# A change to a kernel

A Trainium2 kernel in raw Bass. Each change is traced through the code before it is run; then its result is given, and at the end why.

## The inputs

From the reference program:

~~~python
D_MODEL = 1024
BATCH = 1
SEQ = 512
DEPTH = 2
N_MIXERS = 2
PLE_DIM = 256
CONV_DIM = D_MODEL
CONV_WIDTH = 31
HEAD_DIM = 64
HEADS_PER_GROUP = 8
DILATION_GROUPS = ((128, 1), (512, 4), (2048, 16))
N_GROUPS = len(DILATION_GROUPS)
QKV_DIM = N_GROUPS * HEADS_PER_GROUP * HEAD_DIM
ATTN_OUT_DIM = HEADS_PER_GROUP * HEAD_DIM
BLOCK = 128
ROPE_THETA = 500000.0
ROT_DIM = HEAD_DIM // 4
EPS = 1e-6
NEG_INF = -1e30
N_CONV_LAYERS = (DEPTH + 1) // 2
N_ATTN_LAYERS = DEPTH // 2
OUT_SCALE = (2.0 * DEPTH) ** -0.5
PLE_SCALE = 0.5
DEPTH_2 = 1
CHUNK = 64
ATT_HEADS = 8
ATT_KV_HEADS = 2
ATT_HEAD_DIM = 64
IDX_HEADS = 8
IDX_HEAD_DIM = 64
TOPK_MAX = 256
Q_BLOCK = 128
MLSTM_HEADS = 4
MLSTM_QK_DIM = 64
MLSTM_V_DIM = 128
CONV_WIDTH_2 = 4
MIX_A = ATT_HEADS * ATT_HEAD_DIM
MIX_B = MLSTM_HEADS * MLSTM_V_DIM
D_FF = 2816
D_IN = sum(SPLIT_WIDTHS)
_drawn_inputs = setup_inputs
def setup_inputs(seed=0):
    out = dict(first_inputs(seed))
    for name, value in second_inputs(seed + 1).items():
        if name != "x":
            out[name + "_2"] = value
    return out
def setup_inputs(seed=0):
    import zlib
    import numpy as np
    out = dict(_drawn_inputs(seed))
    spreads = {}
    factors = {'norm_g': 7.191,
     'conv_dw_b': 5.406,
     'conv_ln_g': 8.0,
     'conv_ln_b': 8.0,
     'attn_q_norm': 8.0,
     'attn_k_norm': 8.0,
     'ple_norm_g': 33.731,
     'ffn1_norm_2': 5.276,
     'mix_norm_2': 3.849,
     'q_norm_2': 94.389,
     'k_norm_2': 92.637,
     'idx_k_norm_2': 112.232,
     'conv_b_2': 28.871,
     'b_i_2': 200.0,
     'b_f_2': 39.472,
     'm_head_norm_2': 64.0,
     'ffn2_norm_2': 23.702}
    for name, (base, spread) in spreads.items():
        noise = np.random.default_rng([zlib.crc32(name.encode()), seed]).standard_normal(out[name].shape)
        drawn = base * np.exp(spread * noise) if base else spread * noise
        out[name] = __import__('jax').numpy.asarray(drawn.astype(out[name].dtype))
    for name, factor in factors.items():
        out[name] = (out[name] * factor).astype(out[name].dtype)
    return out
~~~

## The kernel

This version passes the check below. Parts that the changes do not touch are left out, as marked.

~~~python
from collections import defaultdict
from contextlib import ExitStack, contextmanager
import numpy as np
import concourse.bass as bass
from concourse import mybir
P = 128
S = 512
D = 1024
KC = D // P
RING = 4
AHEAD = 3
EPS = 1e-6
NEG = -1e30
TAKEN = -3e38
CONV_W = 31
D_FF = 2816
FF = D_FF // P
HEAD = 64
# ... lines 19 to 43 left out
READS = (8, 8, 8, 8, 40, 4, 8, FF, 8, 28, 16, 4, 8, FF, 8)
TILES = (32, 4, 8, 8, 40, 4, 8, 2 * FF, 24, 28, 16, 4, 8, 2 * FF, 24)
TILES0 = [sum(TILES[:n]) for n in range(15)]
READ0 = [4 + sum(READS[:n]) for n in range(15)]
# ... lines 48 to 59 left out
class Counts:
    def __init__(self):
        self.n, self.rate, self.i = defaultdict(int), {}, None
    def at(self, sem, off=0):
        v = self.n.get(sem, 0) + off
        if self.i is not None and self.rate.get(sem, 0):
            if v <= 0 and not isinstance(sem, str):
                raise ValueError(f"a wait in a loop against {v}: {sem.name}")
            return self.i * self.rate[sem] + v
        return v
    def up(self, sem, by=1):
        self.n[sem] = self.n.get(sem, 0) + by
        return self.at(sem)
    @contextmanager
    def repeat(self, eng, times, rates):
        before = dict(self.n)
        self.rate = rates
        with eng.Fori(0, times) as i:
            self.i = i
            yield i
        self.i = None
        made = {s: v - before.get(s, 0) for s, v in self.n.items() if v != before.get(s, 0)}
        if made != {s: r for s, r in rates.items() if r}:
            raise ValueError("rates: " + str({(s if isinstance(s, str) else s.name): r for s, r in made.items()}))
        for s, r in made.items():
            self.n[s] = before.get(s, 0) + r * times
SLOTS = 10
QK_TILES = (0, 1, 3, 4, 5, 6)
V_TILES = (2, 7, 8)
SUM_SLOT = {t + 1: n for n, t in enumerate(QK_TILES)}
V_SLOT = {t + 1: g for g, t in enumerate(V_TILES)}
# ... lines 91 to 101 left out
FILL_NO = {u: n for n, u in enumerate(FILL)}
# ... lines 103 to 105 left out
BAND = [(HALF_BAND * b, min(HALF_BAND * b + HEAD, P)) for b in range(NQ)] + [(0, P)] * 2
BAND_AT = [HEAD * b for b in range(NQ)] + [NQ * HEAD, NQ * HEAD + P]
PT_COLUMNS = NQ * HEAD + 2 * P
TIMES = {"chunk": 4 * len(QK_TILES), "unit": 4 * UNITS, "step": 4 * (UNITS + 1)}
def build(nc, weights, x_in, ple_in, pos_in, params_in, consts_in, masks_in, out, spill):
    ctx = ExitStack()
    with ctx:
        def sb(name, shape, dt=F32):
            return ctx.enter_context(nc.sbuf_tensor(name, shape, dt))
        def sem(name):
            return ctx.enter_context(nc.semaphore(name))
        sb("edge", [P, LINE - LINE // 4])
        X = sb("X", [P, KC, S])
# ... lines 119 to 121 left out
        H_hi, H_lo = scope(("H_hi", [P, KC, S], F32R), ("H_lo", [P, KC, S], F32R))
        yb_hi, yb_lo, ds_P, ds_PT, ds_acc = scope(
            ("yb_hi", [P, 4, S], F32R), ("yb_lo", [P, 4, S], F32R), ("ds_P", [P, 2, S], F32), ("ds_PT", [P, 2, S], F32),
            ("ds_acc", [P, 9 * P], F32))
# ... lines 126 to 132 stand in the diff
        tmp = sb("tmp", [P, 2, S])
        var = sb("var", [P, S])
        r0 = sb("r0", [P, S])
        rs = sb("rs", [P, S])
        rx = sb("rx", [P, S])
        ps = ctx.enter_context(nc.psum_tensor("ps", [P, 8, S], F32))
# ... lines 139 to 145 left out
        with ExitStack() as s_first:
# ... lines 147 to 158 left out
            (at_raw, at_pair, at_near, at_far, at_T, at_SG, at_Sm, at_PT, at_Yh, at_Yl, at_V, at_st) = scope(
                ("at_raw", [P, 12, S], F32), ("at_pair", [P, 2, S], F32), ("at_near", [P, 4, S], F32), ("at_far", [P, 2 * P], F32),
# ... lines 161 to 163 left out
        mid_hi, mid_lo = scope(("mid_hi", [P, FF, S], F32R), ("mid_lo", [P, FF, S], F32R))
        m_hi, m_lo = scope(("m_hi", [P, KC, S], F32R), ("m_lo", [P, KC, S], F32R))
        with ExitStack() as s_mix:
# ... lines 167 to 173 left out
            with ExitStack() as s_ml:
                ml_U, ml_k, ml_m, ml_h, ml_EB, ml_cT = [s_ml.enter_context(nc.sbuf_tensor(n, sh, F32)) for n, sh in (
                    ("ml_U", [P, 12, S]), ("ml_k", [HEAD, MH, S]), ("ml_m", [HEAD, S]), ("ml_h", [P, S]),
# ... lines 177 to 182 left out
        landed = [sem(f"landed{i}") for i in range(RING)]
        x_loaded = [sem(f"x_loaded{q}") for q in range(4)]
        par_loaded, late_loaded, con_loaded, ple_loaded, mask_loaded, pos_loaded = (sem(n) for n in (
            "par_loaded", "late_loaded", "con_loaded", "ple_loaded", "mask_loaded", "pos_loaded"))
# ... lines 187 to 193 stand in the diff
        act_chain = sem("act_chain")
        dve_chain = sem("dve_chain")
        gated = sem("gated")
        sq_done = sem("sq_done")
# ... lines 198 to 217 left out
        pair_loaded = [sem(f"pair_loaded{i}") for i in range(2)]
        n_done = sem("n_done")
# ... lines 220 to 251 left out
        def begin(k, stage):
            k.n[tile_done], k.n[read_out] = TILES0[stage], READ0[stage]
        def stage_end(eng, own, k, stage):
# ... lines 255 to 261 stand in the diff
                return
            eng.drain().then_inc(ended[own], 1)
            k.up(ended[own])
# ... lines 265 to 267 left out
        def unit_home(a, u):
            if a == 3 and u % 3 == 2:
                return at_raw[:, 0:2, :].rearrange("p a s -> p (a s)")[:, 0:768]
            return at_Sm[:, (u % 3 if a == 3 else u % 2), :]
        def unit_rows(u):
            return slice(HEAD * (u % 2), HEAD * (u % 2) + HEAD), u // 2
# ... lines 274 to 306 left out
        def attention_over(k, chunk=(), unit=(), step=()):
            for kind, sems in (("chunk", chunk), ("unit", unit), ("step", step)):
                for s in sems:
                    k.n[s] = k.n.get(s, 0) + TIMES[kind]
# ... lines 311 to 314 left out
        def slot_bank(j):
            return 7 * (j % 2)
# ... lines 317 to 321 left out
        def _(sp):
            for u in range(RING):
                sp.dma_start(w_raw[:, u, :], weights[u]).then_inc(landed[u], 16)
            for q in range(2):
                sp.dma_start(pl_raw[:, 2 * q:2 * q + 2, :], ple_in[q]).then_inc(ple_loaded, 16)
            sp.dma_start(par[:, PARAMS["w_mq"]:NPARAM], params_in[:, PARAMS["w_mq"]:NPARAM]).then_inc(late_loaded, 16)
# ... lines 328 to 337 stand in the diff
                sp.dma_start(out[:, m:m + 1, :], X[:, m:m + 1, :]).then_inc(stored, 16)
# ... lines 339 to 356 stand in the diff
            k.up(x_summed)
            def link(instr):
                instr.then_inc(act_chain, 1)
                act.wait_ge(act_chain, k.up(act_chain))
            def copy(out_ap, in_ap):
                return act.activation(out_ap, in_ap, ACT.Copy)
            def prep():
                n = k.n.get("prep", 0)
                s = n % RING
# ... lines 366 to 372 stand in the diff
            def square(src):
                n = k.n.get(sq_done, 0)
                if n >= 2:
                    act.wait_ge(sq_used, k.at(sq_done, -1))
                act.activation(sq[:, n % 2, :], src, ACT.Square).then_inc(sq_done, 1)
                k.up(sq_done)
            def logs():
                act.preload_act_table_set("natural_log_exp_and_others")
            def guess(bank, scale, made=None, times=1):
                made = x_totalled if made is None else made
                act.wait_ge(made, k.up(made, times))
                if k.n.get(r0_done, 0):
                    act.wait_ge(rs_done, k.at(r0_done))
                link(act.activation(r0[:, :], ps[:, bank, :], ACT.Ln, bias=col("eps"), scale=scale))
                act.activation(r0[:, :], r0[:, :], ACT.Exp, scale=-0.5).then_inc(r0_done, 1)
                k.up(r0_done)
            def guess_var():
                act.wait_ge(var_done, k.up(var_done))
                link(act.activation(r0[:, :], var[:, :], ACT.Ln))
                act.activation(r0[:, :], r0[:, :], ACT.Exp, scale=-0.5).then_inc(r0_done, 1)
                k.up(r0_done)
            def square_x(m, n=1):
                act.wait_ge(x_summed, k.at(x_summed))
                if k.n.get(r0_done, 0):
# ... lines 397 to 401 left out
            def new_x(m, n, hi, gain, made):
                act.wait_ge(made, k.up(made))
                if hi is not None:
                    for j in range(m, m + n):
                        act.activation(hi[:, j, :], X[:, j, :], ACT.Copy, scale=col(gain, j)).then_inc(split_hi, 1)
                        k.up(split_hi)
                square_x(m, n)
            def split(dst, src_slot=None, src=None):
                act.wait_ge(tmp_done, k.up(tmp_done))
                copy(dst, tmp[:, src_slot, :] if src is None else src).then_inc(split_hi, 1)
# ... lines 412 to 439 left out
            def ffn_up():
                logs()
                guess(4, 1.0 / D)
                with k.repeat(act, FF // 2, {scaled: 2, tmp_done: 2, gated: 2, split_hi: 2, **prep_rates(4)}) as i:
                    for j in range(2):
# ... lines 445 to 450 left out
                        copy(chunk(mid_hi, 2 * i + j), tmp[:, j:j + 1, :]).then_inc(split_hi, 1)
# ... lines 452 to 474 left out
            copy(pl_hi[:, :, :], pl_raw[:, :, :]).then_inc(act_out, 1)
            k.up(act_out)
            k.up(dve_out)
            def conv_gate(c):
                act.wait_ge(tile_done, CONV_DONE["s", c])
# ... lines 480 to 482 left out
            for c in range(KC):
                prep()
                act.wait_ge(read_out, k.up(read_out))
                copy(cv_yh[:, c % 2, PAD:PAD + S], cv_a[:, c % 2, :]).then_inc(y_hi, 1)
# ... lines 487 to 489 left out
                for n, t in enumerate(DVE_TAPS[c][0:2]):
                    act.activation(cv_acc[:, n, t:S], cv_a[:, c % 2, 0:S - t], ACT.Copy if n else ACT.Identity,
                                   bias=0.0 if n else col("taps", 32 * c + CONV_W),
                                   scale=col("taps", 32 * c + CONV_W - 1 - t)).then_inc(taps_begun, 1)
# ... lines 494 to 498 left out
                act.wait_ge(tile_done, CONV_DONE["g", c])
# ... lines 500 to 507 left out
            def projected(t):
                act.wait_ge(tile_done, k.up(tile_done))
                for q in range(2):
# ... lines 511 to 513 left out
                    copy(dst, src).then_inc(read_out, 1)
# ... lines 515 to 524 left out
            for c in range(KC):
                act.wait_ge(n_done, k.up(n_done))
# ... lines 527 to 566 left out
            for c in range(5):
                a = c - 1
                for j in range(SLOTS):
# ... lines 570 to 574 left out
                    for step in ((1, 2) if c == 4 else (2, 1)):
                        if a < 0 or not 0 <= j - step < UNITS:
                            continue
                        if step == 2:
# ... lines 579 to 584 left out
                            copy(at_PT[:, u % 2, 0:NQ * HEAD].rearrange("p (b q) -> p b q", q=HEAD), bands[:, :, 0:HEAD])
                            copy(at_PT[:, u % 2, NQ * HEAD:PT_COLUMNS], turned[:, S:S + 2 * P]).then_inc(pt_done, 1)
# ... lines 587 to 591 left out
                    v = V_SLOT.get(j - 1) if c < 4 else None
                    if j == 0 and a >= 0:
                        v = GROUPS - 1
                    if v is not None:
                        pair = c if j else a
                        act.wait_ge(v_turned, GROUPS * pair + v + 1)
                        copy(at_V[:, 3 * (pair % 2) + v, :], ps[:, 1, :]).then_inc(v_copied, 1)
# ... lines 599 to 603 left out
                    if c < 4:
                        k.up(tile_done)
# ... lines 606 to 609 left out
                            k.up(gated)
                            logs()
                        elif j in V_TILES:
                            pass
# ... lines 614 to 622 stand in the diff
            begin(k, 5)
            act.dma_start(pl_P1[:, :, :], spill).then_inc(restored, 16)
            for m in range(4):
                new_x(2 * m, 2, G_hi, "ple_g1", read_out)
# ... lines 627 to 641 left out
            guess(4, 1.0 / D)
# ... lines 643 to 648 left out
            k.up(tile_done, RAW_TILES)
# ... lines 650 to 656 left out
            for t in range(13):
                if t == 2:
                    act.wait_ge(small_turned, 1)
                    act.activation(IW[:, :, 0:8], ps[:, 4, :].rearrange("p (b r) -> p b r", r=P)[:, :, 0:8],
                                   ACT.Copy, scale=(HEAD ** -0.5) * (8 ** -0.5)).then_inc(small_copied, 1)
# ... lines 662 to 672 left out
                if t == 10:
                    act.wait_ge(small_turned, 2)
                    copy(ml_cT[:, :, 0:4], ps[:, 4, 0:16].rearrange("p (b h) -> p b h", h=4)).then_inc(small_copied, 1)
                if t == 12:
                    act.wait_ge(v_turned, V0 + 1)
                    copy(ml_U[:, 4, :], ps[:, 5, :]).then_inc(v_copied, 1)
# ... lines 679 to 688 left out
                if t >= RAW_TILES:
# ... lines 690 to 693 left out
                    act.wait_ge(tile_done, k.up(tile_done))
                    copy(first_out(t), ps[:, bank_of(TILES0[9] + t), :]).then_inc(read_out, 1)
                    k.up(read_out)
                if 0 <= t - 4 < MH:
# ... lines 698 to 700 left out
                    copy(ml_k[:, h, :], ps[HEAD:P, 7, :]).then_inc(qk_copied, 1)
# ... lines 702 to 709 left out
            for s_ in range(15):
# ... lines 711 to 713 left out
                if s_ == 10:
                    act.wait_ge(v_turned, V0 + MH + 1)
                    copy(ds_kvi[:, 2, :], ps[:, 7, :]).then_inc(v_copied, 1)
                if s_ < 3:
                    act.wait_ge(v_turned, V0 + s_ + 2)
                    copy(ml_U[:, 5 + s_, :], ps[:, 5 if s_ == 0 else 7, :]).then_inc(v_copied, 1)
# ... lines 720 to 745 left out
                if s_ < len(MIX_TILES):
                    act.wait_ge(tile_done, k.up(tile_done))
# ... lines 748 to 765 left out
            for u in range(32):
# ... lines 767 to 770 left out
                copy(ds_PT[:, u % 2, 0:n], ps[:, 6 + u % 2, 0:n]).then_inc(pt_done, 1)
# ... lines 772 to 780 left out
                if u - 1 in FILL and FILL[u - 1][0] != "pb":
                    kind, n = FILL[u - 1]
                    act.wait_ge(tile_done, TILES0[10] + FILL_NO[u - 1] + 1)
                    copy(mb[:, n, :] if kind == "gb" else gate_a(n), ps[:, FILL_NO[u - 1] % 2, :]).then_inc(read_out, 1)
# ... lines 785 to 802 left out
            for m in range(4):
                prep()
                act.wait_ge(tmp_done, k.up(tmp_done))
                copy(m_hi[:, 2 * m:2 * m + 2, :], mb[:, 2 * m:2 * m + 2, :]).then_inc(split_hi, 1)
# ... lines 807 to 820 left out
        def _(dve):
            k = Counts()
            k.up(x_summed)
            def link(instr):
# ... lines 825 to 838 stand in the diff
                link(dve.tensor_scalar(var[:, :], ps[:, bank, :], scale, EPS, ALU.mult, ALU.add))
                refine(to)
            def refine(to):
                link(dve.tensor_tensor(to[:, :], r0[:, :], r0[:, :], ALU.mult))
                link(dve.scalar_tensor_tensor(to[:, :], to[:, :], -0.5, var[:, :], ALU.mult, ALU.mult))
                dve.scalar_tensor_tensor(to[:, :], to[:, :], 1.5, r0[:, :], ALU.add, ALU.mult).then_inc(rs_done, 1)
                dve.wait_ge(rs_done, k.up(rs_done))
            def head_var(bank):
                dve.wait_ge(sq_used, k.up(sq_used))
                dve.scalar_tensor_tensor(var[:, :], ps[:, bank, :], 1.0 / HEAD, ex[:, :], ALU.mult, ALU.add)\
# ... lines 849 to 853 left out
            def sum_x(n=1):
                dve.wait_ge(x_squared, k.up(x_squared))
                for j in range(n):
                    src = r0[:, :] if n == 1 else sq[:, j, :]
                    instr = dve.tensor_tensor(var[:, :], var[:, :], src, ALU.add)
# ... lines 859 to 862 left out
            def split_x(m, n, hi, lo, gain):
                if hi is not None:
                    for j in range(m, m + n):
                        dve.wait_ge(split_hi, k.up(split_hi))
                        dve.scalar_tensor_tensor(lo[:, j, :], X[:, j, :], col(gain, j), hi[:, j, :].bitcast(F32),
                                                 ALU.mult, ALU.subtract).then_inc(split_lo, 1)
                        k.up(split_lo)
                sum_x(n)
            def add_x(m, n, src, scale, made):
                dve.scalar_tensor_tensor(X[:, m:m + n, :], src, scale, X[:, m:m + n, :], ALU.mult, ALU.add)\
                    .then_inc(made, 1)
                dve.wait_ge(made, k.up(made))
            def split(dst, src, hi):
                dve.wait_ge(split_hi, k.up(split_hi))
                dve.tensor_tensor(dst, src, hi.bitcast(F32), ALU.subtract).then_inc(split_lo, 1)
# ... lines 878 to 890 left out
            def ple(pl_P, hi, lo, gain):
# ... lines 892 to 894 left out
                for u in range(KC):
# ... lines 896 to 898 left out
                    dve.wait_ge(tile_done, k.up(tile_done))
                    dve.tensor_tensor(tmp[:, v, :], ps[:, bank_of(k.n["prep"] - AHEAD - 1), :], rx[:, :], ALU.mult)\
# ... lines 901 to 908 left out
            def adds_to_x(parts, scale, hi, lo, gain, squared=True, between=None, moved=()):
# ... lines 910 to 918 left out
                for u in range(KC):
# ... lines 920 to 922 left out
                    first = parts == 1 and u < KC - 1
                    if not first:
                        aside(u)
                    dve.wait_ge(tile_done, k.up(tile_done, parts))
# ... lines 927 to 931 left out
            def ffn_up():
                newton(4, 1.0 / D, rx)
                with k.repeat(dve, FF // 2, {scaled: 2, read_out: 2, tmp_done: 2, gated: 2, split_hi: 2, split_lo: 2,
                                             tile_done: 4, **prep_rates(4)}) as i:
                    for j in range(2):
                        prep()
                        dve.wait_ge(tile_done, k.up(tile_done))
                        dve.tensor_tensor(sq[:, j, :], ps[:, bank_of(k.n["prep"] - AHEAD - 1), :], rx[:, :],
                                          ALU.mult).then_inc(scaled, 1)
                        k.up(scaled)
                        prep()
                        dve.wait_ge(tile_done, k.up(tile_done))
                        dve.tensor_tensor(tmp[:, j, :], ps[:, bank_of(k.n["prep"] - AHEAD - 1), :], rx[:, :],
                                          ALU.mult).then_inc(read_out, 1)
# ... lines 946 to 968 left out
            for c in range(KC):
# ... lines 970 to 975 left out
                dve.tensor_tensor(cv_yl[:, c % 2, PAD:PAD + S], a, cv_yh[:, c % 2, PAD:PAD + S].bitcast(F32),
                                  ALU.subtract).then_inc(y_lo, 1)
# ... lines 978 to 996 left out
                dve.wait_ge(tile_done, CONV_DONE["d", c])
                dve.tensor_tensor(cv_Y[:, c, :], cv_acc[:, 0, :], ps[:, 5, :], ALU.add).then_inc(y_done, 1)
# ... lines 999 to 1003 left out
            for c in range(KC):
                dve.scalar_tensor_tensor(cv_Y[:, c, :], ps[:, 6, :], -1.0 / D, cv_Y[:, c, :], ALU.mult, ALU.add)\
                    .then_inc(n_done, 1)
# ... lines 1007 to 1076 left out
            for c in range(5):
                a = c - 1
                for j in range(SLOTS):
                    if c < 4 and j - 1 in SUM_SLOT:
                        head_var(1)
                    if a >= 0 and 0 <= j <= UNITS:
# ... lines 1083 to 1086 left out
                        if u >= 0:
                            st, probs = at_st[:, u % 4, :], unit_home(a, u)
                            link(dve.tensor_tensor_reduce(
                                out=probs[:, S:S + 2 * P], in0=ps[:, far_bank(a, u), 0:2 * P], in1=at_far[:, :],
                                scale=HEAD ** -0.5, scalar=TAKEN, op0=ALU.add, op1=ALU.max, accum_out=st[:, 3:4]))
# ... lines 1092 to 1094 left out
                        if j < UNITS:
                            dve.tensor_tensor_reduce(
                                out=unit_home(a, j)[:, 0:S], in0=ps[:, near_bank(a, j), :], in1=at_near[:, j // 2, :],
                                scale=HEAD ** -0.5, scalar=TAKEN, op0=ALU.add, op1=ALU.max,
                                accum_out=at_st[:, j % 4, 0:1]).then_inc(near_done, 1)
                    if c < 4:
                        prep()
                        if c == 0 and j == 0:
                            newton(4, 1.0 / D, rx)
# ... lines 1104 to 1106 left out
                        dve.wait_ge(e_done, UNITS * a + u + 1)
                        link(dve.reciprocal(st[:, 3:4], st[:, 2:3]))
                        dve.tensor_scalar(probs, probs, st[:, 3:4], None, ALU.mult).then_inc(p_done, 1)
                    if c < 4:
                        k.up(tile_done)
                        k.up(read_out)
                        if j == 9 or j in V_TILES:
                            dve.wait_ge(tile_done, k.at(tile_done))
                        if j == 9:
                            dve.wait_ge(v_turned, GROUPS * c + 2)
                            dve.tensor_tensor(at_SG[:, c % 2, :], ps[:, slot_bank(j), :], rx[:, :], ALU.mult).then_inc(read_out, 1)
                        elif j in V_TILES:
                            g = V_TILES.index(j)
                            if g == 2 or g == 0 and c:
                                dve.wait_ge(v_turned, GROUPS * c + (g == 2))
                            dve.tensor_tensor(value_rows(c, g), ps[:, slot_bank(j), :], rx[:, :], ALU.mult).then_inc(read_out, 1)
                    if c < 4 and j - 1 in SUM_SLOT:
                        head_newton()
                        n = SUM_SLOT[j - 1]
                        raw, pair = at_raw[:, 6 * (c % 2) + n, :], at_pair[:, n % 2, :]
                        even, odd = ((at_C[:, :], at_S[:, :]), (at_T[:, 0, :], at_T[:, 1, :]))[n % 2]
                        dve.wait_ge(pair_loaded[n % 2], 64 * (3 * c + n // 2 + 1))
                        dve.tensor_tensor(pair, pair, odd, ALU.mult)
                        link(dve.tensor_tensor(raw, raw, even, ALU.mult))
                        link(dve.tensor_tensor(raw, raw, pair, ALU.add))
                        dve.tensor_tensor(raw, raw, rs[:, :], ALU.mult).then_inc(n_done, 1)
                        dve.wait_ge(n_done, k.up(n_done))
# ... lines 1134 to 1140 left out
            for m in range(4):
# ... lines 1142 to 1144 left out
                dve.wait_ge(tile_done, k.up(tile_done))
# ... lines 1146 to 1163 left out
            def first_raw(t):
                dve.wait_ge(tile_done, TILES0[9] + t + 1)
# ... lines 1166 to 1197 left out
            def masked(u):
# ... lines 1199 to 1204 left out
                link(dve.tensor_tensor_reduce(out=ds_P[:, u % 2, 0:n], in0=ps[:, 4 + u % 2, 0:n], in1=bias,
                                              scale=HEAD ** -0.5, scalar=TAKEN, op0=ALU.add, op1=ALU.max,
# ... lines 1207 to 1216 left out
            for t in range(13):
# ... lines 1218 to 1239 left out
                if t == MH + 1:
# ... lines 1241 to 1244 left out
                    dve.tensor_scalar(ml_g[:, 1, :], ml_g[:, 1, :], par[0:4, PARAMS["b_f"]:PARAMS["b_f"] + 1],
                                      None, ALU.add).then_inc(gates_in, 1)
                if t == 7:
# ... lines 1248 to 1255 left out
                    dve.tensor_tensor(ml_m[32:32 + MH, :], ml_m[0:MH, :], g[:, 2, :], ALU.subtract).then_inc(gates_done, 1)
                if t == IDX_TILE + 2:
                    newton(4, 1.0 / HEAD, rs, sq_used)
                    dve.scalar_tensor_tensor(ds_kvi[:, 1, :], ds_kvi[:, 1, :], col("idx_norm"), rs[:, :], ALU.mult,
                                             ALU.mult).then_inc(n_done, 1)
# ... lines 1261 to 1264 left out
            for s_ in range(15):
                h, phase = divmod(s_, 3)
                if s_ - 1 in HEAD_SUMS:
                    dve.wait_ge(sq_used, k.up(sq_used))
                    dve.tensor_scalar(var[:, :], ps[:, 7, :], 1.0 / (P if HEAD_SUMS[s_ - 1][0] == "h" else HEAD), EPS,
                                      ALU.mult, ALU.add).then_inc(var_done, 1)
# ... lines 1271 to 1298 left out
                if s_ - 1 in HEAD_SUMS:
                    kind, m = HEAD_SUMS[s_ - 1]
                    head_newton()
                    if kind == "c":
                        src, gain = dsa_chunk(m)
                        dve.scalar_tensor_tensor(src, src, col(gain), rs[:, :], ALU.mult, ALU.mult)\
                            .then_inc(n_done, 1)
                        dve.wait_ge(n_done, k.up(n_done))
# ... lines 1307 to 1318 left out
            def gate(u):
                m = FILL[u][1]
                dve.wait_ge(tile_done, TILES0[10] + FILL_NO[u] + 1)
# ... lines 1322 to 1327 left out
            def out_lo(c):
                dve.wait_ge(split_hi, k.up(split_hi))
                q = slice(c * P, (c + 1) * P)
                dve.tensor_tensor(ya_lo[:, :, q], ps[:, 2 + c % 2, :].rearrange("p (c q) -> p c q", q=P),
                                  ya_hi[:, :, q].bitcast(F32), ALU.subtract).then_inc(split_lo, 1)
                k.up(split_lo)
            for u in range(32):
# ... lines 1335 to 1344 left out
                for b, rounds in UNIT_ROUNDS.get(u, ()):
                    for _ in range(rounds):
                        top_eight(allowed(b))
                    if all(b != other for n in range(u + 1, 32) for other, _ in UNIT_ROUNDS.get(n, ())):
# ... lines 1349 to 1354 left out
            for m in range(4):
                prep()
                dve.wait_ge(gated, k.up(gated))
                dve.wait_ge(tile_done, k.up(tile_done))
# ... lines 1359 to 1361 left out
                dve.tensor_tensor(y, y, g, ALU.add).then_inc(tmp_done, 1)
# ... lines 1363 to 1377 left out
        def _(pe):
            k = Counts()
            k.up(x_summed)
# ... lines 1381 to 1387 stand in the diff
                    for n, (b, x_hi, x_lo) in enumerate(blocks):
                        if between is not None:
                            between(n)
# ... lines 1391 to 1397 stand in the diff
                                           skip_group_check=between is not None)
                mm.then_inc(tile_done, 1)
# ... lines 1400 to 1412 stand in the diff
                    if b == KC - 1:
                        mm.then_inc(tile_done, 1)
                        if which == 0 and first_done is not None:
                            first_done()
            def by_turns():
                return [(which, b) for b in range(KC) for which in range(2)]
            def held_back(late, filling):
                first, second = [(0, b) for b in range(KC)], [(1, b) for b in range(KC)]
                return first[:KC - late] + second[:filling] + first[KC - late:] + second[filling:]
            def arrivals(per=1):
                return [k.n[split_lo] - KC // per + 1 + n // per for n in range(KC)]
            def blocks(hi, lo, n=KC, at=0, first=0):
                return [(first + b, hi[:, at + b, :], lo[:, at + b, :]) for b in range(n)]
            def single(hi, lo, arriving=None, least=0, between=None):
                pe.wait_ge(read_out, max(least, k.at(read_out, -3)))
                tile([(bank_of(k.n["tile"]), True, True, blocks(hi, lo))], arriving, between=between)
                k.up(read_out)
            def pair(hi, lo, arriving=None):
                pe.wait_ge(read_out, k.at(read_out, -1))
                for n in range(2):
                    tile([(bank_of(k.n["tile"]), True, True, blocks(hi, lo))], None if n else arriving)
# ... lines 1434 to 1448 left out
            def ple(hi, lo, late, filling, least=(0,) * KC):
                pe.wait_ge(read_out, max(least[1], k.at(read_out, -2)))
                two_tiles([bank_of(k.n["tile"] + n) for n in range(2)], hi, lo, arrivals(), held_back(late, filling), norm)
                k.up(read_out, 2)
                for u in range(2, KC):
                    single(hi, lo, None, least[u])
                squared()
                k.up(split_lo, KC)
            def down(first, last_pair):
                for m in range(KC):
                    pe.wait_ge(read_out, max(first if m // 2 % 2 == last_pair // 2 else first - 1, k.at(read_out, -3)))
                    for part in range(3):
                        n = min(KC, FF - KC * part)
                        made = [k.n[split_lo] - FF + 1 + KC * part + b for b in range(n)]
# ... lines 1463 to 1465 left out
            def up():
                for u in range(2):
                    pe.wait_ge(read_out, k.at(read_out, -1))
                    tile([(bank_of(k.n["tile"]), True, True, blocks(H_hi, H_lo))], None if u else arrivals())
                    if u == 0:
# ... lines 1471 to 1477 stand in the diff
            begin(k, 0)
            pe.wait_ge(con_loaded, 16)
            for q in range(4):
# ... lines 1481 to 1490 left out
            for c in range(KC):
                if c + 1 < KC:
                    a = 2 * ((c + 1) % 2)
                    if c:
                        pe.wait_ge(read_out, READ0[0] + c)
# ... lines 1496 to 1504 left out
                tile([(5, True, True, [(n, cv_yh[:, c % 2, PAD - t:PAD - t + S], cv_yl[:, c % 2, PAD - t:PAD - t + S])
                                       for n, t in enumerate(PE_TAPS[c])])])
# ... lines 1507 to 1536 left out
            pe.wait_ge(read_out, READ0[1] + 6)
# ... lines 1538 to 1552 left out
            def step_scores(a, v):
                near, far = (v + 1 if v + 1 < UNITS else None), (v if v >= 0 else None)
                q = 6 * (a % 2)
                if near is not None:
                    rows, r = unit_rows(near)
                    if near == 0:
                        pe.wait_ge(n_done, normed + len(QK_TILES) * a + 2)
# ... lines 1560 to 1565 left out
                if far is not None:
                    rows, r = unit_rows(far)
                    if far == 0:
                        pe.wait_ge(n_done, normed + len(QK_TILES) * (a + 1))
                    if a == 3 and far == 1:
                        pe.wait_ge(v_copied, GROUPS * 4)
                        pe.wait_ge(var_done, 4 * len(QK_TILES))
                    elif UNITS * a + far:
                        pe.wait_ge(m_done, UNITS * a + far - (a == 3 and far > 1))
                    for g in (1, 2):
                        mm = pe.matmul(ps[:, far_bank(a, far), (g - 1) * P:g * P], at_raw[rows, q + 2 * g, r:S:4],
                                       at_raw[rows, q + 2 * g + 1, r:S:4], start=True, stop=True)
                mm.then_inc(s_done, 1)
            def two_values(a, first):
                if first == 0:
# ... lines 1581 to 1583 left out
                pe.wait_ge(pt_done, UNITS * a + first + 2)
                r = unit_rows(first)[1]
                for b in (4, 5, 0, 1, 2, 3):
                    for u in (first, first + 1):
# ... lines 1588 to 1605 left out
                if j % 2 and 0 <= j - 3 < UNITS:
                    two_values(a, j - 3)
                if 0 <= j - 1 < UNITS:
                    turn_probs(a, j - 1)
# ... lines 1610 to 1616 stand in the diff
                return mm
            for c in range(5):
# ... lines 1619 to 1625 stand in the diff
                        pe.wait_ge(read_out, k.at(read_out, -1))
                        tile([(slot_bank(j), True, True, blocks(H_hi, H_lo))], arrivals() if first else None)
                        k.up(read_out)
                        if first:
# ... lines 1630 to 1638 left out
                    if c < 4 and j in V_SLOT:
# ... lines 1640 to 1643 left out
                        else:
                            pe.wait_ge(var_done, len(QK_TILES) * c + (2, 6)[g])
# ... lines 1646 to 1649 left out
                    if c < 4 and j in SUM_SLOT:
                        n = len(QK_TILES) * c + SUM_SLOT[j]
# ... lines 1652 to 1656 left out
                    if c < 4 and j == SLOTS - 1:
                        step_scores(c, -1)
            attention_over(k, unit=(near_done, m_done, p_done, t_done, pt_done, o_done), step=(s_done,), chunk=(r0_done, rs_done, n_done, var_done))
            k.up(split_lo, 4)
            stage_end(pe, "pe", k, 4)
            begin(k, 5)
            first_projection(1, range(3))
# ... lines 1664 to 1671 stand in the diff
                tile([(2 * (m % 2) + n, True, True, blocks(at_Yh, at_Yl, n=4, first=4 * n)) for n in range(2)])
                k.up(read_out)
            squared(4)
            k.up(split_lo, KC)
            stage_end(pe, "pe", k, 5)
            begin(k, 6)
            ple(G_hi, G_lo, 4, 4, [READ0[6] - 1] * 2 + [READ0[6]] * 2 + [0] * 4)
# ... lines 1679 to 1683 left out
            down(READ0[8], bank_of(TILES0[8] - 2))
# ... lines 1685 to 1695 left out
            def index_pairs(b):
                def pair(n):
                    if n % 2 == 0:
                        return
                    if n == 1 and b == 1:
                        pe.wait_ge(read_out, k.at(read_out))
                        pe.wait_ge(n_done, k.up(n_done))
# ... lines 1703 to 1705 left out
                    for h in (n - 1, n):
                        rows = slice(HEAD * (h % 2), HEAD * (h % 2) + HEAD)
# ... lines 1708 to 1712 left out
            for t in range(13):
# ... lines 1714 to 1717 left out
                elif t == RAW_TILES:
                    pe.wait_ge(read_out, max(READ0[9] - 3 + bank_of(k.n["tile"]), k.at(read_out, -2)))
# ... lines 1720 to 1764 left out
            for s_ in range(15):
                h, phase = divmod(s_, 3)
                if s_ == 14:
                    pe.wait_ge(n_done, k.at(n_done, 5))
# ... lines 1769 to 1873 left out
            pe.wait_ge(read_out, max(READ0[12] - 1, k.at(read_out, -2)))
# ... lines 1875 to 1919 left out
    at = [0]
# ... lines 1921 to 2029 left out
~~~

## The check

Each version is built for the chip and then run in the instruction-level simulator with its race detector on. The run must end, and the outputs must be finite and agree with the reference within bounds. A version can fail by a data race, a semaphore race, a deadlock, NaN or inf, wrong values, a read of memory that it has not written, or a refusal by the build. The simulator fills memory that was never written with NaN and refuses most reads of bytes that still belong to an earlier tile.

## Change 1, to the kernel above

~~~diff
--- before.py
+++ after.py
@@ -126,7 +126,7 @@
         sb("H_room", [P, 2 * KC, S])
         w_raw = sb("w_raw", [P, RING, D])
         w_hi = sb("w_hi", [P, RING, D], F32R)
-        w_lo = sb("w_lo", [P, RING, D], F32R)
+        w_lo = sb("w_lo", [P, RING, D])
         par = sb("par", [P, PARAM_ROW])
         con = sb("con", [P, NCONST])
         sq = sb("sq", [P, 2, S])
@@ -187,7 +187,7 @@
         stored, spilled, restored, x_kept, x_back = (sem(n) for n in (
             "stored", "spilled", "restored", "x_kept", "x_back"))
         hi_done = sem("hi_done")
-        lo_done = sem("lo_done")
+        lo_landed = [sem(f"lo_landed{i}") for i in range(RING)]
         tile_done = sem("tile_done")
         read_out = sem("read_out")
         ended = {e: sem(f"ended_{e}") for e in ("act", "dve", "pe", "pool")}
@@ -255,7 +255,7 @@
             for s, v in k.n.items():
                 if stage == 9 and s in (s_done, m_done, e_done, p_done):
                     continue
-                if v and s not in (tile_done, read_out, "prep", "tile") and s not in landed:
+                if v and s not in (tile_done, read_out, "prep", "tile") and s not in landed + lo_landed:
                     if followed.setdefault((stage, s), v) != v:
                         raise ValueError(f"stage {stage}, {own}: {s.name} {v}, others {followed[stage, s]}")
             if stage not in BARRIERS:
@@ -328,10 +328,10 @@
             n_tiles = sum(TILES)
             with sp.Fori(1, n_tiles // RING) as i:
                 for u in range(RING):
-                    sp.wait_ge(lo_done, RING * i + u - RING + 1)
+                    sp.wait_ge(lo_landed[u], 16 * i)
                     sp.dma_start(w_raw[:, u, :], weights[RING * i + u]).then_inc(landed[u], 16)
             for n in range(n_tiles // RING * RING, n_tiles + AHEAD):
-                sp.wait_ge(lo_done, n - RING + 1)
+                sp.wait_ge(lo_landed[n % RING], 16 * (n // RING))
                 sp.dma_start(w_raw[:, n % RING, :], weights[n % N_TILES]).then_inc(landed[n % RING], 16)
             for m in range(KC):
                 sp.wait_ge(read_out, READ0[LAST] + m + 1)
@@ -339,18 +339,30 @@
             sp.wait_ge(stored, 16 * KC)
         @block.gpsimd
         def _(pool):
+            def low(n):
+                u = n % RING
+                pool.wait_ge(hi_done, n + 1)
+                pool.dma_start(w_lo[:, u, :], w_raw[:, u, :], accum_op=ALU.add).then_inc(lo_landed[u], 16)
+            first = TILES0[4] + AHEAD + 1
+            for n in range(first):
+                low(n)
             pool.wait_ge(dve_out, PAIR_CLEARED)
             for c in range(4):
-                for i, j in enumerate(QK_TILES):
-                    n = len(QK_TILES) * c + i
-                    raw = at_raw[:, 6 * (c % 2) + i, :]
-                    pool.wait_ge(read_out, READ0[4] + SLOTS * c + j + 1)
-                    if n >= 2:
-                        pool.wait_ge(n_done, KC + n - 1)
-                    for h in range(2):
-                        for to, of in ((0, 8), (8, 0)):
-                            pool.dma_start(at_pair[h * HEAD + to:h * HEAD + to + 8, n % 2, :],
-                                           raw[h * HEAD + of:h * HEAD + of + 8, :]).then_inc(pair_loaded[n % 2], 16)
+                for j in range(SLOTS):
+                    if j in QK_TILES:
+                        i = QK_TILES.index(j)
+                        n = len(QK_TILES) * c + i
+                        raw = at_raw[:, 6 * (c % 2) + i, :]
+                        pool.wait_ge(read_out, READ0[4] + SLOTS * c + j + 1)
+                        if n >= 2:
+                            pool.wait_ge(n_done, KC + n - 1)
+                        for h in range(2):
+                            for to, of in ((0, 8), (8, 0)):
+                                pool.dma_start(at_pair[h * HEAD + to:h * HEAD + to + 8, n % 2, :],
+                                               raw[h * HEAD + of:h * HEAD + of + 8, :]).then_inc(pair_loaded[n % 2], 16)
+                    low(first + SLOTS * c + j)
+            for n in range(first + 4 * SLOTS, sum(TILES)):
+                low(n)
         @block.scalar
         def _(act):
             k = Counts()
@@ -366,7 +378,8 @@
                 act.wait_ge(landed[s], k.up(landed[s], 16))
                 if n >= RING:
                     act.wait_ge(tile_done, k.at("prep", 1 - RING))
-                copy(w_hi[:, s, :], w_raw[:, s, :]).then_inc(hi_done, 1)
+                copy(w_hi[:, s, :], w_raw[:, s, :])
+                act.activation(w_lo[:, s, :].bitcast(F32R), w_raw[:, s, :], ACT.Copy, scale=-1.0).then_inc(hi_done, 1)
                 k.up("prep")
             def prep_rates(tiles, **more):
                 return {"prep": tiles, **{landed[s]: 4 * tiles for s in range(RING)}}
@@ -614,9 +627,8 @@
                         else:
                             act.wait_ge(tile_done, k.at(tile_done))
                             raw = at_raw[:, 6 * (c % 2) + QK_TILES.index(j), :]
+                            square(ps[:, slot_bank(j), :])
                             copy(raw, ps[:, slot_bank(j), :]).then_inc(read_out, 1)
-                            act.wait_ge(read_out, k.at(read_out))
-                            square(raw)
             split(at_Yh[:, 3, :], 0)
             attention_over(k, unit=(m_done, e_done, t_done, pt_done, o_done), chunk=(n_done,))
             stage_end(act, "act", k, 4)
@@ -825,14 +837,9 @@
                 instr.then_inc(dve_chain, 1)
                 dve.wait_ge(dve_chain, k.up(dve_chain))
             def prep():
-                n = k.n.get("prep", 0)
-                s = n % RING
-                dve.wait_ge(hi_done, k.up(hi_done))
-                dve.tensor_tensor(w_lo[:, s, :], w_raw[:, s, :], w_hi[:, s, :].bitcast(F32), ALU.subtract)\
-                    .then_inc(lo_done, 1)
                 k.up("prep")
             def prep_rates(tiles):
-                return {"prep": tiles, hi_done: tiles}
+                return {"prep": tiles}
             def newton(bank, scale, to, made=None, times=1):
                 k.up(x_totalled if made is None else made, times)
                 dve.wait_ge(r0_done, k.up(r0_done))
@@ -1381,7 +1388,7 @@
             def tile(groups, arriving=None, room=None, between=None):
                 s = k.n.get("tile", 0) % RING
                 k.up("tile")
-                pe.wait_ge(lo_done, k.up(lo_done))
+                pe.wait_ge(lo_landed[s], k.up(lo_landed[s], 16))
                 for bank, first, last, blocks in groups:
                     if room is not None and bank in room:
                         pe.wait_ge(read_out, room[bank])
@@ -1391,7 +1398,7 @@
                         if arriving is not None:
                             pe.wait_ge(split_lo, arriving[n])
                         wh = w_hi[:, s, b * P:(b + 1) * P]
-                        wl = w_lo[:, s, b * P:(b + 1) * P]
+                        wl = w_lo[:, s, b * P:(b + 1) * P].bitcast(F32R)
                         for q, (w, x) in enumerate(((wh, x_hi), (wh, x_lo), (wl, x_hi))):
                             mm = pe.matmul(ps[:, bank, :], w, x, start=first and n == 0 and q == 0,
                                            stop=last and n == len(blocks) - 1 and q == 2,
@@ -1400,13 +1407,13 @@
             def two_tiles(banks, hi, lo, arriving, order, first_done=None):
                 slots = [(k.n["tile"] + n) % RING for n in range(2)]
                 k.up("tile", 2)
-                ready = [k.up(lo_done), k.up(lo_done)]
+                ready = [k.up(lo_landed[s], 16) for s in slots]
                 for which, b in order:
                     if b == 0:
-                        pe.wait_ge(lo_done, ready[which])
+                        pe.wait_ge(lo_landed[slots[which]], ready[which])
                     pe.wait_ge(split_lo, arriving[b])
                     wh = w_hi[:, slots[which], b * P:(b + 1) * P]
-                    wl = w_lo[:, slots[which], b * P:(b + 1) * P]
+                    wl = w_lo[:, slots[which], b * P:(b + 1) * P].bitcast(F32R)
                     for q, (w, x) in enumerate(((wh, hi), (wh, lo), (wl, hi))):
                         mm = pe.matmul(ps[:, banks[which], :], w, x[:, b, :], start=b == 0 and q == 0,
                                        stop=b == KC - 1 and q == 2, skip_group_check=True)
@@ -1471,7 +1478,7 @@
                         norm()
                     tile([(bank_of(k.n["tile"]), True, True, blocks(H_hi, H_lo))])
                     k.up(read_out)
-                with k.repeat(pe, FF // 2 - 1, {"tile": 4, lo_done: 4, read_out: 2}):
+                with k.repeat(pe, FF // 2 - 1, {"tile": 4, read_out: 2, **{lo: 16 for lo in lo_landed}}):
                     for u in range(2):
                         pair(H_hi, H_lo)
                 k.up(split_lo, FF)
@@ -1610,7 +1617,8 @@
             def first_projection(n, pairs):
                 s = k.n["tile"] % RING
                 for b in pairs:
-                    wh, wl = (w[:, s, (4 * n + b) * P:(4 * n + b + 1) * P] for w in (w_hi, w_lo))
+                    wh = w_hi[:, s, (4 * n + b) * P:(4 * n + b + 1) * P]
+                    wl = w_lo[:, s, (4 * n + b) * P:(4 * n + b + 1) * P].bitcast(F32R)
                     for q, (w, x) in enumerate(((wh, at_Yh), (wh, at_Yl), (wl, at_Yh))):
                         mm = pe.matmul(ps[:, n, :], w, x[:, b, :], start=b == 0 and q == 0, stop=b == 3 and q == 2,
                                        skip_group_check=True)
@@ -1619,7 +1627,8 @@
                 a = c - 1
                 for j in range(SLOTS):
                     if c == 4 and j == 9:
-                        pe.wait_ge(lo_done, k.n[lo_done] + 1)
+                        s = k.n["tile"] % RING
+                        pe.wait_ge(lo_landed[s], k.n[lo_landed[s]] + 16)
                         first_projection(0, range(3))
                     if c < 4:
                         first = c == 0 and j == 0
@@ -1664,8 +1673,8 @@
             pe.wait_ge(split_lo, k.at(split_lo))
             first_projection(0, (3,))
             first_projection(1, (3,)).then_inc(tile_done, 1)
+            k.up(lo_landed[k.n["tile"] % RING], 16)
             k.up("tile")
-            k.up(lo_done)
             k.up(read_out)
             for m in range(1, 4):
                 pe.wait_ge(read_out, k.at(read_out, -1))
~~~

### Trace

1. The hunks, in order.
 - `w_lo` changes from F32R to F32 with the same bytes.
 - `lo_done` becomes four semaphores `lo_landed[0..3]`.
 - The stage check in `stage_end` skips `lo_landed`.
 - SP's reload waits move to `lo_landed`, both in the Fori and in the tail.
 - The gpsimd block gains `low(n)`, an accumulating DMA `w_raw` onto `w_lo`. There are 56 before the attention part, 40 inside it, and the rest after.
 - ACT `prep` also writes `w_lo` with scale -1.0; `hi_done` moves to that second instruction.
 - ACT in attention squares from PSUM before the copy into `at_raw`. Its wait on its own `read_out` is gone.
 - DVE `prep` loses `wait_ge(hi_done, ...)` and the subtraction.
 - PE `tile`, `two_tiles`, `up`, `first_projection` and the stage 4/5 edge use `lo_landed` and a bitcast `w_lo`.

2. Arithmetic and legality of the new low part. ACT writes the rounded -w, then the DMA adds w, leaving w - hi, the same quantity as before. `accum_op` is issued from gpsimd; the Trainium skill (DMA: Bandwidth & Descriptors) gives accumulation to SWDGE and says a float32r destination casts. Here both sides are F32, so no cast is requested. Whether the builder objects to an F32R bitcast of bytes last written by a DMA as F32 is not shown. The size of `w_lo` is unchanged, and the semaphore count grows by three.

3. Slot reuse. For n = 4, u = 0, SP waits `lo_landed[0]` at 16*1, which is met when low(0) lands. Its DMA waited for `hi_done` 1, so ACT has also read `w_raw`. In a middle trip, i = 37, the wait is 592, which is tile 144+u landed. `sum(TILES)` is 296, so the tail runs n = 296, 297, 298 against 16*74, met by lows 292 to 294. ACT overwrites `w_lo[s]` for n only after `tile_done` reaches n-3, so tile n-4 is finished and its accumulation landed. Two accumulations on one slot are never in flight together. This closes.

4. `hi_done` now sits on the second ACT instruction only. The first, writing `w_hi`, is ahead of it on ACT, whose queue the skill calls strict FIFO. PE reaches `w_hi` through `lo_landed`, which follows `hi_done`. Nothing suspicious is established there.

5. Can the gpsimd queue block itself? `TILES0[4]` is 32+4+8+8 = 52, so `first` = 56 and lows 0..55 come first. hi(55) needs `tile_done` 52 and is ACT's prep of slot (0,0), which needs nothing from the pair DMAs. At slot s the pair DMA waits for tile 52+s, while lows to 55+s are issued. low(56+s) waits for ACT's prep in slot s+1, which needs `tile_done` 53+s. The last trip, s = 39, issues low(95) with no pair DMA behind it. `n_done` at n = 2 (slot 3) needs chunk 0, finished by DVE in slot 2. No cycle shows.

6. Does squaring first block ACT? Square n waits for the sum of square n-2. For slot 3, that sum is in PE's slot 1, ahead of tile 3 in PE order. For slot 5, it is in PE's slot 4. ACT has already waited for the tile, so this closes. The copy follows the square and carries `read_out`, so one increment still covers both PSUM reads.

7. Which engine increments `read_out` in stage 4, and what orders the increments? `READ0[4]` is 4+32 = 36. Slots 0, 1, 3, 4, 5, 6 are read by ACT through `copy(raw, ...).then_inc(read_out, 1)`. Slots 2, 7, 8 are read by DVE through `dve.tensor_tensor(value_rows(c, g), ...).then_inc(read_out, 1)`, and slot 9 through `dve.tensor_tensor(at_SG[:, c % 2, :], ...).then_inc(read_out, 1)`. Intended values are slot 0 → 37, slot 1 → 38, slot 2 → 39.
 Gpsimd waits for slot 1 with `READ0[4] + SLOTS * c + j + 1` = 38. PE's tile 3, back in bank 7, waits `k.at(read_out, -1)` = 38 as well. Both are sound only if DVE's slot 2 increment cannot come before ACT's slot 1 increment.

8. What ordered them before? In iteration j = 2 DVE ran `prep()`, which waited for the `hi_done` of tile 57. ACT produces that in its own slot 2, after the slot 1 copy and after `act.wait_ge(read_out, k.at(read_out))`. So DVE could not increment for slot 2 until ACT's slot 1 increment had happened. Both links are removed: DVE's `prep` is only `k.up("prep")`, and ACT's wait is deleted.

9. Is another path left at c = 0, j = 2? DVE's `head_var(1)` waits for `sq_used` of chunk 0, since `SUM_SLOT[1]` is 0; that is PE's slot 1 and depends on ACT's square of slot 0. `a` is -1, so no attention wait applies. `newton` runs only at j = 0. Then comes `tile_done` for tile 54. PE starts that tile after `read_out` 37 (slot 0) and after `lo_landed[2]` for tile 54, whose `hi_done` 55 ACT made before slot 0. For g = 0 and c = 0 there is no `v_turned` wait. `head_newton()` stands after the value read. Nothing printed requires ACT's slot 1 copy.

10. Following it: ACT copies slot 0 (37) and is late with slot 1; DVE reads slot 2 and increments to 38. Gpsimd's wait for 38 passes and its pair DMAs read `at_raw[:, 1, :]`, which ACT may not have written. PE's own protection is weaker too. Its slot 2 sum waited for square 1, which used to follow the completed copy; now the square precedes it. Tile 3 may then write bank 7 while ACT still copies it.

11. The same shape recurs at slot 7: ACT's slot 6 increment and DVE's slot 7 increment, where g = 1 has no `v_turned` wait. Slot 7's `head_var` concerns slot 5. Other stages also lost DVE's `hi_done` edge, but their deciding lines are partly left out.

12. PE bookkeeping. `up` repeats 10 trips with 4 tiles each, one per slot, so 16 per `lo_landed` matches. The stage 5 edge counts the slot before `k.up("tile")`, so the right slot. The early wait in (4,9) uses the uncounted value plus 16, which is right.

13. Weighing. The weight pipeline, queue order and counts hold. The fault is the shared counter `read_out`: a wait for 38 can be met by ACT's slot 1 or DVE's slot 2. The resulting memory races on `at_raw` and bank 7 follow from that wait, so the ambiguous semaphore is met first. A builder objection to the bitcast is possible but unsupported. The forecast is a semaphore race in stage 4.

Verdict before the run: it fails with a semaphore race (chance of passing: 8 in 100).

### Result

The version failed with a semaphore race.

~~~text
SemaphoreRace: DVE (I-4063) increments semaphore 125:read_out from 38 to 39 and is not ordered after Pool (I-246)'s wait for it >= 38, which can be met by Activation (I-1399) (incremented it to 38) and also by this update: on hardware the wait may pass after either.
~~~

## Trying a fix

Steps 7 to 9 name it: Pool's wait for `read_out` 38 should count Activation's slot 1 copy, but DVE's slot 2 read can meet it. Step 11's slot 7 matches. DVE must wait for all earlier reads; the printed `gate` likely lost the same order.

~~~diff
--- before.py
+++ after.py
@@ -1124,4 +1124,5 @@
                             dve.tensor_tensor(at_SG[:, c % 2, :], ps[:, slot_bank(j), :], rx[:, :], ALU.mult).then_inc(read_out, 1)
                         elif j in V_TILES:
+                            dve.wait_ge(read_out, k.at(read_out, -1))
                             g = V_TILES.index(j)
                             if g == 2 or g == 0 and c:
@@ -1327,4 +1328,5 @@
                 m = FILL[u][1]
                 dve.wait_ge(tile_done, TILES0[10] + FILL_NO[u] + 1)
+                dve.wait_ge(read_out, READ0[10] + FILL_NO[u])
                 dve.wait_ge(gated, sigmoids + m + 1)
                 dve.tensor_tensor(mb[:, 2 * m:2 * m + 2, :], mb[:, 2 * m:2 * m + 2, :], ps[:, 0:2, :], ALU.mult)\
~~~

At slot 2 DVE waits for 38, at slot 7 for 43 in chunk 0, so its increment follows the Activation increments that Pool and PE count. Activation's earlier slots need nothing from the later DVE read, so no cycle appears. The wait in `gate` assumes one read per fill tile, as 16 tiles and 16 reads suggest. The main risk is another order lost with `hi_done` in a partly left-out stage. A pass is somewhat more likely than not. Chance of passing: 57 in 100.

The patched version passed the check.

The run confirms that the two hunks together pass the simulator's check; the patched version was not run on a chip. The wait in the `V_TILES` branch cures the fault and keeps the square from PSUM ahead of the copy. It gives up DVE's freedom to read slots 2 and 7 before ACT has read the slots before them. The wait in `gate` rests on left-out lines, and no run tested either hunk alone.

## Why change 1 failed

The message reports that an increment which a wait did not count is not ordered after that wait. The rule is that such an increment, if the wait can also be met by it, must be ordered after the wait, or after the increments that the wait counted. Before the change, `wait_ge(hi_done, ...)` in DVE's `prep()` protected these lines: ACT makes that increment in the same slot, behind its copy of the slot before. ACT's own call of `prep()` in that loop stands in left-out lines. A chip could be harmed: the code lets Pool's DMA read `at_raw[:, 1, :]` before ACT writes it, and PE's tile 3 overwrite bank 7 early (not run).

The trace in hindsight. The forecast was right, and for the right cause. Steps 7 to 10 decided it and hold. Recounts agree: `READ0[4]` 36, `first` 56, 296 tiles, tail wait 16*74. The second site, in step 11, is not named by the message; the patched version guards it too, with a DVE wait of 43 in the first chunk. The pass settles for the check the doubt in step 2 about the F32R bitcast of bytes that a DMA accumulated, and it bears out the queue and weight pipeline of steps 3, 5 and 12. It also shows that ACT's deleted wait on its own `read_out` need not come back for the check. Step 6 leaned on left-out lines for PE's sums themselves; only their condition, `j in SUM_SLOT`, is printed. Step 11 left other stages open; they pass in the simulator with the added wait in `gate`.

To carry over. When work moves off an engine and its wait goes with it, list each counter that engine shares with another. For each wait that counts the other engine's earlier increment but not this engine's next one, check that the next one still comes after the increments that the wait counts, or after the wait itself.
